# A change to a kernel

A Trainium2 kernel in raw Bass. Each change is traced through the code before it is run; then its result is given, and at the end why.

## The inputs

From the reference program:

~~~python
D_MODEL = 1024
BATCH = 1
SEQ = 256
DEPTH = 1
CTX_LEN = 256
GRID_W = 64
D_MIX = D_MODEL
S5_WIDTH = D_MIX // 2
S5_GROUP = 16
S5_GROUPS = S5_WIDTH // S5_GROUP
S5_STATE = 64
FOURIER_WIDTH = D_MIX - S5_WIDTH
FOURIER_GROUPS = 4
FOURIER_GROUP = FOURIER_WIDTH // FOURIER_GROUPS
PEER_HEADS = 8
PEER_KEYS = 128
PEER_EXPERTS = PEER_KEYS * PEER_KEYS
PEER_TOPK = 16
PEER_DKEY = 256
PEER_HALF = PEER_DKEY // 2
PEER_CHUNK = 128
N_MOD = 6
RMS_EPS = 1e-6
DT_MIN = 1e-3
DT_MAX = 1e-1
POS_BASE = 10000.0
kernel_name = 'hymba_s5_fnet_peer_dit_layer'
_drawn_inputs = setup_inputs
def setup_inputs(seed: int = 0) -> dict:
    key = jax.random.key(seed)
    ks = jax.random.split(key, 32)
    f32 = jnp.float32
    nrm = lambda k, shape, s: jax.random.normal(k, shape, f32) * s
    L, G, N, P = DEPTH, S5_GROUPS, S5_STATE, S5_GROUP
    lam_re = -0.5 + nrm(ks[16], (L, 2, G, N), 0.01)
    lam_im = math.pi * jnp.arange(N, dtype=f32) + nrm(ks[17], (L, 2, G, N), 0.01)
    log_dt = jax.random.uniform(ks[18], (L, 2, G), f32, math.log(DT_MIN), math.log(DT_MAX))
    return {
        'x': nrm(ks[0], (BATCH, SEQ, D_MODEL), 1.0),
        'c': nrm(ks[1], (BATCH, D_MODEL), 1.0),
        'ctx': nrm(ks[2], (BATCH, CTX_LEN, D_MODEL), 1.0),
        'c_ctx': nrm(ks[3], (D_MODEL,), 1.0),
        'w_mod': nrm(ks[4], (L, D_MODEL, N_MOD * D_MODEL), D_MODEL ** -0.5),
        'b_mod': nrm(ks[5], (L, N_MOD * D_MODEL), 0.01),
        'norm1_g': 1.0 + nrm(ks[6], (L, D_MODEL), 0.05),
        'norm2_g': 1.0 + nrm(ks[7], (L, D_MODEL), 0.05),
        'w_in': nrm(ks[8], (L, D_MODEL, D_MIX), D_MODEL ** -0.5),
        'w_out': nrm(ks[9], (L, D_MIX, D_MODEL), D_MIX ** -0.5),
        's5_lam_re': lam_re,
        's5_lam_im': lam_im,
        's5_log_dt': log_dt,
        's5_b_re': nrm(ks[10], (L, 2, G, N, P), (2 * P) ** -0.5),
        's5_b_im': nrm(ks[11], (L, 2, G, N, P), (2 * P) ** -0.5),
        's5_c_re': nrm(ks[12], (L, 2, G, P, N), N ** -0.5),
        's5_c_im': nrm(ks[13], (L, 2, G, P, N), N ** -0.5),
        's5_d': nrm(ks[14], (L, S5_WIDTH), 1.0),
        'w_glu': nrm(ks[15], (L, S5_WIDTH, S5_WIDTH), S5_WIDTH ** -0.5),
        'b_glu': nrm(ks[19], (L, S5_WIDTH), 0.01),
        'w_fourier': nrm(ks[20], (L, FOURIER_GROUPS, FOURIER_GROUP, FOURIER_GROUP), FOURIER_GROUP ** -0.5),
        'peer_w_q': nrm(ks[21], (L, D_MODEL, PEER_HEADS * PEER_DKEY), D_MODEL ** -0.5),
        'peer_sub_keys': nrm(ks[22], (L, PEER_HEADS, 2, PEER_KEYS, PEER_HALF), PEER_HALF ** -0.5),
        'peer_u': nrm(ks[23], (L, PEER_EXPERTS, D_MODEL), D_MODEL ** -0.5),
        'peer_v': nrm(ks[24], (L, PEER_EXPERTS, D_MODEL), 1.0),
        'final_g': 1.0 + nrm(ks[25], (D_MODEL,), 0.05),
    }
def setup_inputs(seed=0):
    import zlib
    import numpy as np
    out = dict(_drawn_inputs(seed))
    spreads = {}
    factors = {}
    for name, (base, spread) in spreads.items():
        noise = np.random.default_rng([zlib.crc32(name.encode()), seed]).standard_normal(out[name].shape)
        drawn = base * np.exp(spread * noise) if base else spread * noise
        out[name] = __import__('jax').numpy.asarray(drawn.astype(out[name].dtype))
    for name, factor in factors.items():
        out[name] = (out[name] * factor).astype(out[name].dtype)
    return out
~~~

## The kernel

This version passes the check below. Parts that the changes do not touch are left out, as marked.

~~~python
from contextlib import ExitStack
import numpy as np
import concourse.bass as bass
from concourse import mybir
P = 128
D = 1024
KD = D // P
SEQ = 256
GRID_W = 64
G, NS, Q = 32, 64, 16
T = 8
C = SEQ // T
SEGS, SEG_LEN = 8, 2 * C // 8
SW = G * Q
FG = 4
HEADS, KEYS, TOPK = 8, 128, 16
SLOTS = 20
NT = SEQ // P
U_RING, V_RING = 8, 8
EPS = 1e-6
ROUND = 12582912.0
TWO_PI = 6.283185
GELU_K = 0.7978845608028654
GELU_C = 0.044715
LOWEST = -3.0e38
V_C, V_CCTX, V_BMOD, V_N1, V_N2, V_BGLU, V_D, V_ROWS = 0, 8, 16, 64, 72, 80, 84, 88
SH1, SC1, G1, SH2, SC2, G2 = range(6)
V_BANKS = (4, 5, 7)
WM_RING = 3
def hybrid_layer(nc, x, c, ctx_in, c_ctx, w_mod, b_mod, norm1_g, norm2_g, w_in, w_out, lam_re, lam_im,
                 log_dt, b_re, b_im, c_re, c_im, d_skip, w_glu, b_glu, w_fourier, peer_w_q, sub_keys,
                 peer_u, peer_v, final_g, pos, small_const, dft_const, parity_const, out, stop=99):
    F = mybir.dt.float32
    U32 = mybir.dt.uint32
    ALU = mybir.AluOpType
    ACT = mybir.ActivationFunctionType
    AX = mybir.AxisListType.X
    stack = ExitStack()
    with stack:
        def sem(name):
            return stack.enter_context(nc.semaphore(name))
        def region(name, cols):
            return stack.enter_context(nc.sbuf_tensor(name, [P, cols], F))
# ... lines 44 to 48 left out
        psum = stack.enter_context(nc.psum_tensor("psum", [P, 8 * 512], F))
        bank = [psum[:, 512 * i:512 * (i + 1)] for i in range(8)]
        wm = [R1[:, 2048 * s:2048 * (s + 1)] for s in range(WM_RING)]
        GC = [R1[:, 6144 + 1024 * r:7168 + 1024 * r].rearrange("p (i n) -> p i n", i=NT) for r in range(2)]
        w_in_s = [R1[:, 8192 + 4096 * z:12288 + 4096 * z].rearrange("p (k n) -> p k n", k=KD) for z in range(2)]
        Vrow = R1[:, 8192:12288].rearrange("p (b a r n) -> p b a r n", b=8, a=2, r=2)
        M = R1[:, 8192:12288].rearrange("p (g n) -> p g n", g=G)
# ... lines 56 to 63 left out
        W = R2[:, :].rearrange("p (g r n) -> p g r n", g=G, r=2)
        Khalf = [[R2[:, 3072 + 512 * (2 * d + h):3584 + 512 * (2 * d + h)].rearrange("p (i n) -> p i n", i=4) for h in range(2)]
                 for d in range(2)]
        KK = R2[:, 1024:1984].rearrange("p (i e q) -> p i e q", i=4, e=15)
# ... lines 68 to 72 left out
        CA = [R3[:, 5120 * r:5120 * (r + 1)].rearrange("p (g s q) -> p g s q", g=G, s=10) for r in range(2)]
# ... lines 74 to 76 left out
        Z = R3[:, 10240:14336]
        ca_scr = R3[:, 14336:15616]
        Us = R3[:, 14336:16384].rearrange("p (g c) -> p g c", g=G)
        VS = Z.rearrange("p (c r g) -> p c r g", c=2 * C, r=2)
# ... lines 81 to 119 left out
        CW = [R4[:, 6400 + 512 * r:6912 + 512 * r] for r in range(2)]
        dtmp = R4[:, 7424:9472]
        S2 = R4[:, 7424:9472].rearrange("p (r g c) -> p r g c", r=2, g=G)
# ... lines 123 to 156 left out
        kk_dram = nc.dram_tensor("kk_dram", [G, Q, 15 * Q], F).ap()
# ... lines 158 to 163 left out
        ca_pool, tab_ready = sem("ca_pool"), sem("tab_ready")
# ... lines 165 to 174 left out
        gg_done, fft_done, y_done, yt_done = sem("gg_done"), sem("fft_done"), sem("y_done"), sem("yt_done")
# ... lines 176 to 188 left out
        scan_step, s2_act, s2_dve = sem("scan_step"), sem("s2_act"), sem("s2_dve")
        f_ready, k_ready, kk_ready = sem("f_ready"), sem("k_ready"), sem("kk_ready")
        cw_ready, gg_ready, mix_f, mix_s5 = sem("cw_ready"), sem("gg_ready"), sem("mix_f"), sem("mix_s5")
# ... lines 192 to 202 left out
            def __init__(self, eng, s):
                self.eng, self.sem, self.n = eng, s, 0
            def step(self, ins):
                ins.then_inc(self.sem, 1)
                self.n += 1
            def after(self):
                self.eng.wait_ge(self.sem, self.n)
            def link(self, ins):
                self.step(ins)
                self.after()
        def query_place(n):
            return (bank[6 + n % 2] if n < HEADS else bank[6])[:, 0:2 * P]
        def projected(i, n):
            return bank[(4, 2)[i] + n // 4][:, P * (n % 4):P * (n % 4 + 1)]
        def score_place(n):
            return (bank[4 + n % 2] if n < HEADS else bank[7])[:, 0:2 * P]
        def wait_alone(eng, s, value, passed):
            eng.wait_ge(s, value)
            if not isinstance(value, int):
                eng.sem_inc(passed, 1)
        def spread(ap, axis, shape):
            return ap.unsqueeze(axis).to_broadcast(shape)
        block = stack.enter_context(nc.Block())
        @block.sync
        def _(sp):
            def load(dst, src, s):
                sp.dma_start(dst, src).then_inc(s, 16)
            load(R5[:, 0:180], small_const, const_in)
            for src, row, rows in ((c, V_C, 8), (c_ctx, V_CCTX, 8), (b_mod, V_BMOD, 48), (norm1_g, V_N1, 8),
# ... lines 232 to 240 left out
            def load_mod(n):
                pair, k = n // KD, n % KD
                if n >= WM_RING:
                    sp.wait_ge(mod_done, n - WM_RING + 1)
                load(wm[n % WM_RING], w_mod[P * k:P * (k + 1), 2 * D * pair:2 * D * (pair + 1)], wm_in[n % WM_RING])
            for n in range(KD):
                load_mod(n)
            for half in range(2):
                load(w_in_s[half], w_in[:, SW * half:SW * (half + 1)].rearrange("(k p) n -> p k n", p=P), win_in[half])
            for n in range(KD, KD + 6):
                load_mod(n)
            sp.wait_ge(w_T, 8)
            sp.wait_ge(ca_pool, 1)
            load(dft, dft_const, dft_in)
            load(parity, parity_const, dft_in)
            load(wf_s.rearrange("p (j n) -> p j n", j=FG), w_fourier.rearrange("j c n -> c j n"), dft_in)
            for n in range(KD + 6, KD + 12):
                load_mod(n)
            sp.wait_ge(kk_ready, 1)
            for i in range(4):
                sp.dma_start(kk_dram[8 * i:8 * i + 8].rearrange("g q n -> (g q) n"),
                             KK[:, i].rearrange("p e q -> p (e q)")).then_inc(kk_out, 16)
            sp.wait_ge(kk_out, 64)
            for t in range(T):
                load(M[Q * t:Q * (t + 1)], kk_dram[:, :, Q * (T - 1 - t):Q * (2 * T - 1 - t)].rearrange("g q n -> q g n"), m_in)
            sp.wait_ge(f_done, 2)
            load(w_glu_s, w_glu.rearrange("(k p) n -> p k n", p=P), glu_in)
            load(xr, x.rearrange("(i p) n -> p i n", p=P), xr_in)
            for n in range(KD + 12, KD + 15):
                load_mod(n)
            sp.wait_ge(gg_done, 4)
            load(posr, pos.rearrange("(i p) n -> p i n", p=P), xr_in)
            sp.wait_ge(s2_act, 1)
            sp.wait_ge(s2_dve, 1)
            load(keys_nat, sub_keys.rearrange("h s k d -> k (h s) d"), keys_in)
            load(w_out_s, w_out.rearrange("(k p) n -> p k n", p=P), wout_in)
            load_mod(3 * KD - 1)
            if stop < 3:
                sp.wait_ge(keys_in, 16)
                return
            sp.wait_ge(y_done, 1)
            sp.wait_ge(glu_done, 1)
            sp.wait_ge(xt_T, 4)
            load(w_q_s[:, 4:8], peer_w_q[D // 2:D].rearrange("(k p) n -> p k n", p=P), wq_first_in)
            sp.wait_ge(mod_done, 3 * KD)
            for cols, s in ((slice(0, 4 * P), wq_first_in), (slice(4 * P, 2 * HEADS * P), wq_in)):
                load(w_q_s[:, 0:4, cols], peer_w_q[0:D // 2, cols].rearrange("(k p) n -> p k n", p=P), s)
            load(fgb, final_g.partition_broadcast(P), fg_in)
            for i in range(NT):
                sp.wait_ge(out_row, i + 1)
                sp.dma_start(out[P * i:P * (i + 1), :], rowA).then_inc(out_done, 16)
            sp.wait_ge(out_done, 16 * NT)
        @block.tensor
        def _(pe):
# ... lines 295 to 314 left out
            def mod_block(n):
                slot, k = n % WM_RING, n % KD
                pe.wait_ge(wm_in[slot], 16 * (n // WM_RING + 1))
                if n == 0:
                    pe.wait_ge(cact_ready, 1)
                    pe.wait_ge(rows_cleared, 1)
                if k == 0 and n:
                    pe.wait_ge(mrow_ready, n // KD)
                for j in range(4):
                    last = nc.tensor.matmul(bank[6][32 * j:32 * j + 2, :], cact[:, k:16:8],
                                            wm[slot][:, 512 * j:512 * (j + 1)], start=(k == 0), stop=(k == KD - 1))
                last.then_inc(mod_done, 1)
            def mod_transpose(pair):
                pe.wait_ge(mrow_ready, pair + 1)
                if pair:
                    pe.wait_ge(mod_read, 2 * pair)
                else:
                    pe.wait_ge(par_ready, 1)
                for m in range(4):
                    last = nc.tensor.transpose(bank[7][:, P * m:P * (m + 1)], mrow[pair][:, P * m:P * (m + 1)], ident)
                last.then_inc(modT_done, 1)
# ... lines 336 to 350 left out
            def w_transpose(ready, count, tmp, first):
                pe.wait_ge(ready, count)
                if count > 1:
                    pe.wait_ge(w_ready, 4 * (count - 1) - (2 if first == 4 else 0))
                elif first == 4:
                    pe.wait_ge(bb_ready, 1)
# ... lines 357 to 364 left out
            def z_tile(tt):
                for k in range(KD):
                    last = nc.tensor.matmul(bank[tt][:, :], hT[:, k, P * tt:P * (tt + 1)], w_in_s[0][:, k, :],
                                            start=(k == 0), stop=(k == KD - 1))
                last.then_inc(z_done, 1)
            def u_transpose():
                pe.wait_ge(zg_act, 1)
                pe.wait_ge(zg_dve, 1)
                pe.wait_ge(z_evac, 4)
                for g in range(G):
                    last = nc.tensor.transpose(bank[g // 8][:, 2 * C * (g % 8):2 * C * (g % 8 + 1)],
                                               Z[64:128, P * g:P * (g + 1)], ident[64:128, 64:128])
                    if g % 8 == 7:
                        last.then_inc(u_T, 1)
            def v_rows(b):
                if b >= 4:
                    pe.wait_ge(vr_ready[b % 2], (b - 4) // 2 + 1)
                for a in range(2):
                    for h in range(2):
                        g = 4 * b + 2 * a + h
                        last = nc.tensor.matmul(bank[b % 4][64 * h:64 * (h + 1), 2 * P * a:2 * P * (a + 1)],
                                                Us[:, g, :], W[:, g, :, :].rearrange("p r n -> p (r n)"), start=True, stop=True)
                last.then_inc(vr_done, 1)
            def v_transpose(b):
                pe.wait_ge(vr_ready[b % 2], b // 2 + 1)
                if b >= len(V_BANKS):
                    pe.wait_ge(vs_act, b - len(V_BANKS) + 1)
                    pe.wait_ge(vs_dve, b - len(V_BANKS) + 1)
                for a in range(2):
                    for r in range(2):
                        at = 2 * P * r + P * a
                        last = nc.tensor.transpose(bank[V_BANKS[b % len(V_BANKS)]][:, at:at + P],
                                                   Vrow[:, b, a, r, :], ident)
                last.then_inc(v_done, 1)
            def v_products():
                pe.wait_ge(u_ready, 4)
                pe.wait_ge(w_ready, 16)
                v_rows(0)
                v_rows(1)
                for b in range(8):
                    v_transpose(b)
                    if b < 6:
                        v_rows(b + 2)
# ... lines 408 to 415 left out
            pe.wait_ge(w_ready, 16)
            for n in range(KD, KD + 3):
                mod_block(n)
            u_transpose()
            v_products()
            if stop < 2:
                return
            for n in range(KD + 3, KD + 6):
                mod_block(n)
            pe.wait_ge(vs_act, 8)
            pe.wait_ge(vs_dve, 8)
            pe.wait_ge(ca_ready, 1)
            pe.wait_ge(ca_pool, 1)
            for i in range(4):
                for h in range(2):
                    for d in range(2):
                        rows, first = slice(64 * d, 64 * (d + 1)), 2 * d
                        at = 2 * P * (i % 2) + P * h
                        for r in range(2):
                            for j in range(4):
                                g = 8 * i + 2 * j
                                last = nc.tensor.matmul(bank[2 + 2 * d + i // 2][32 * j:32 * (j + 1), at:at + P],
                                                        Bb[r][rows, g:g + 2, :].rearrange("p g q -> p (g q)"),
                                                        CA[r][rows, g + h, first:first + T, :].rearrange("p s q -> p (s q)"),
                                                        start=(r == 0), stop=(r == 1))
            last.then_inc(k_done, 1)
            for n in range(KD + 6, KD + 9):
# ... lines 443 to 455 left out
            for r, m in enumerate((cosC, sinC)):
                nc.tensor.matmul(bank[4 + r][:, :], m, wf_s, start=True, stop=True).then_inc(cw_done, 1)
            mod_transpose(1)
            pe.wait_ge(f_ready, 2)
            pe.wait_ge(cw_ready, 2)
            for r in range(2):
                for i in range(NT):
                    for j in range(FG):
                        last = nc.tensor.matmul(bank[2 * r + i][:, P * j:P * (j + 1)], fT[:, j, P * i:P * (i + 1)],
                                                CW[r][:, P * j:P * (j + 1)], start=True, stop=True)
                    last.then_inc(gg_done, 1)
            pe.wait_ge(m_in, T * 16)
            pe.wait_ge(s2_act, 1)
            pe.wait_ge(s2_dve, 1)
            for i in range(8):
                for r in (None, 0, 1):
                    for j in range(4):
                        g = 8 * j + i
                        o = bank[2 + i // 4][C * j:C * (j + 1), P * (i % 4):P * (i % 4 + 1)]
                        if r is None:
                            nc.tensor.matmul(o, Us[:, g, C:2 * C], M[:, g, :], start=True, stop=False)
                        else:
                            last = nc.tensor.matmul(o, S2[:, r, g, :], CA[r][:, g, 1:1 + T, :].rearrange("p s q -> p (s q)"),
                                                    start=False, stop=(r == 1))
            last.then_inc(y_done, 1)
            pe.wait_ge(y_act, 1)
            pe.wait_ge(y_dve, 1)
            for j in range(4):
                for t in range(T):
                    last = nc.tensor.transpose(bank[2 + j][:, C * t:C * (t + 1)], Yc[C * j:C * (j + 1), t, :],
                                               ident[C * j:C * (j + 1), C * j:C * (j + 1)])
            last.then_inc(yt_done, 1)
            pe.wait_ge(gg_ready, 4)
            for j in range(FG):
                for n, (r, i) in enumerate(((0, 0), (0, 1), (1, 0), (1, 1))):
                    last = nc.tensor.matmul(bank[j // 2][:, SEQ * (j % 2):SEQ * (j % 2 + 1)],
                                            GC[r][:, i, P * j:P * (j + 1)], (cosL, nsinL)[r][:, i, :],
                                            start=(n == 0), stop=(n == 3))
                if j % 2:
                    last.then_inc(fft_done, 1)
            pe.wait_ge(g2y_ready, 1)
            pe.wait_ge(glu_in, 16)
            for n in range(4):
                for k in range(4):
                    last = nc.tensor.matmul(bank[4 + n // 2][:, SEQ * (n % 2):SEQ * (n % 2 + 1)],
# ... lines 501 to 516 left out
            def out_projection(i, first, last_n):
                for n in range(first, last_n):
                    for k in range(KD):
                        last = nc.tensor.matmul(projected(i, n),
                                                w_out_s[:, k, P * n:P * (n + 1)], mixT[:, k, P * i:P * (i + 1)],
                                                start=(k == 0), stop=(k == KD - 1))
                if last_n == KD:
                    last.then_inc(o_done, 1)
# ... lines 525 to 542 left out
            def rows_of_h2(i):
                pe.wait_ge(kt_ready, 4)
                for k in range(KD):
                    last = nc.tensor.transpose(bank[2 * i + k // 4][:, P * (k % 4):P * (k % 4 + 1)], h2T[:, k, :], ident)
                last.then_inc(h2_pd, 1)
            def queries(i, h):
                n = HEADS * i + h
                if n >= 2:
                    pe.wait_ge(q_ready, n - 1 if n < HEADS else n)
                for s in range(2):
                    for k in range(KD):
                        at = 2 * P * h + P * s
                        last = nc.tensor.matmul(query_place(n)[:, P * s:P * (s + 1)],
                                                w_q_s[:, k, at:at + P], h2T[:, k, :], start=(k == 0), stop=(k == KD - 1))
                last.then_inc(q_done, 1)
            def scores(i, h):
                n = HEADS * i + h
                pe.wait_ge(q_ready, n + 1)
                if n >= 2:
                    pe.wait_ge(s_ready, n - 1 if n < HEADS else n)
                for s in range(2):
                    last = nc.tensor.matmul(score_place(n)[:, P * s:P * (s + 1)],
                                            qT[:, h % 2, s, :], kT[:, 2 * h + s, :], start=True, stop=True)
                last.then_inc(s_done, 1)
# ... lines 567 to 594 left out
            def add_up(h_at, h, first, last_head):
                for j in range(TOPK):
                    pe.wait_ge(diag_ready, h_at * TOPK + (j + 1))
                    pe.wait_ge(v_in[j % V_RING], h_at * 32 + 16 * (j // V_RING + 1))
                    for b in range(2):
                        last = nc.tensor.matmul(bank[4 + b][:, :], diag[:, j % 8, :], Vring[:, j % V_RING, 512 * b:512 * (b + 1)],
                                                start=(first and j == 0), stop=(last_head and j == TOPK - 1))
                    last.then_inc(v_used, 1)
            def row_of_x1(i):
                pe.wait_ge(s_ready, 2 * HEADS)
                if i:
                    pe.wait_ge(out_row, 1)
                for k in range(KD):
                    last = nc.tensor.transpose(bank[6 + k // 4][:, P * (k % 4):P * (k % 4 + 1)],
                                               x1T[:, k, P * i:P * (i + 1)], ident)
                last.then_inc(x1r_done, 1)
# ... lines 611 to 633 left out
        def _(dve):
# ... lines 635 to 654 left out
            A_, B_, C_ = dtmp[:, 128:768], dtmp[:, 768:1408], ptmp[:, 0:640]
# ... lines 656 to 724 left out
            def mean_square(n, total, cols):
                v.tensor_scalar(ms[:, 0:cols], total, 1.0 / D, EPS, ALU.mult, ALU.add).then_inc(ms_ready, 1)
            def inverse_root(n, out_, cols):
                m, r, q = ms[:, 0:cols], root[:, 0:cols], newton[:, 0:cols]
                dve.wait_ge(root_ready, n)
                ch.link(v.reciprocal(r, r))
                ch.link(v.tensor_tensor(q, r, r, ALU.mult))
                ch.link(v.tensor_tensor(q, q, m, ALU.mult))
                ch.link(v.tensor_scalar(q, q, -0.5, 1.5, ALU.mult, ALU.add))
                ch.link(v.tensor_tensor(out_, r, q, ALU.mult))
# ... lines 735 to 744 left out
            def mod_out(pair):
                dve.wait_ge(modT_done, pair + 1)
                for a in range(2):
                    part = 2 * pair + a
                    src = bank[7][:, :].rearrange("p (m a j x) -> p a j m x", m=4, a=2, j=2)[:, a, :, :, 0:2]
                    bias = vecT[:, V_BMOD + KD * part:V_BMOD + KD * (part + 1)].rearrange("p (j m) -> p j m", j=2)
                    v.tensor_tensor(modS[:, part].rearrange("p (j m) w -> p j m w", j=2), src,
                                    spread(bias, 3, [P, 2, 4, 2]), ALU.add).then_inc(mod_read, 1)
# ... lines 753 to 791 left out
            def z_permute():
                for side in range(2):
                    dve.wait_ge(zc_in[side], 32)
                src = Z[0:64, :].rearrange("p (t g q) -> p g t q", t=T, g=G)
                dst = Z[64:128, :].rearrange("p (g t q) -> p g t q", g=G, t=T)
                v.tensor_copy(dst[:, 0:16], src[:, 0:16]).then_inc(zg_dve, 1)
            def v_backward():
                dve.wait_ge(u_T, 4)
                for b in range(8):
                    if b % 2 == 0:
                        dve.wait_ge(vr_done, b + 2)
                        v.tensor_copy(Vrow[:, b + 1].rearrange("p a r n -> p (a r n)"), bank[(b + 1) % 4][:, :]).then_inc(vr_ready[1], 1)
                    dve.wait_ge(v_done, b + 1)
                    src = bank[V_BANKS[b % len(V_BANKS)]][64:128, :].rearrange("p (r g s c) -> p g r s c", g=4, r=2, s=2)
                    dst = VS[64:128].rearrange("p (s c) r g -> p g r s c", s=2)[:, 4 * b:4 * b + 4]
                    for r in range(2):
                        last = v.tensor_copy(dst[:, :, r], src[:, :, r, :, ::-1])
                    last.then_inc(vs_dve, 1)
            def advance(prev, cur, table, scr, base):
                n = cur.shape[1] if len(cur.shape) == 3 else 1
                shape = [P, 2] + list(cur.shape[1:])
                tab = table if n == 1 else spread(table, 2, shape)
                v.tensor_tensor(scr, spread(prev, 1, shape), tab, ALU.mult).then_inc(scan_step, 1)
                dve.wait_ge(scan_step, base + 1)
                v.tensor_tensor(cur, cur, scr[:, 0], ALU.add).then_inc(scan_step, 1)
                dve.wait_ge(scan_step, base + 2)
                w = "p n (r g) -> p n r g" if n > 1 else "p (r g) -> p r g"
                c4, s4 = cur.rearrange(w, r=2), scr[:, 1].rearrange(w, r=2)
                swapped = s4[:, :, ::-1] if n > 1 else s4[:, ::-1]
                v.tensor_tensor(c4, c4, swapped, ALU.add).then_inc(scan_step, 1)
                dve.wait_ge(scan_step, base + 3)
            z_permute()
            ca_batch(4)
            v_backward()
            if stop < 2:
                return
            dve.wait_ge(vs_act, 8)
            dve.wait_ge(vs_dve, 8)
            seg = VS.rearrange("p (s j) r g -> p s j (r g)", s=SEGS)
            a8 = A8.rearrange("p k r g -> p k (r g)")
            scr_seg = scan_scr[0][:, 0:2 * SEGS * 64].rearrange("p (k s x) -> p k s x", k=2, s=SEGS)
            scr_one = scan_scr[0][:, 0:128].rearrange("p (k x) -> p k x", k=2)
            powers = scan_tab.rearrange("p k j r g -> p k j (r g)")
            with dve.Fori(1, SEG_LEN) as j:
                advance(seg[:, :, bass.ds(j - 1, 1)][:, :, 0], seg[:, :, bass.ds(j, 1)][:, :, 0], a8, scr_seg, (j - 1) * 3)
            steps = 3 * (SEG_LEN - 1)
            dve.wait_ge(tab_ready, 1)
            with dve.Fori(1, SEGS) as s:
                advance(seg[:, bass.ds(s - 1, 1)][:, 0, SEG_LEN - 1], seg[:, bass.ds(s, 1)][:, 0, SEG_LEN - 1],
                        powers[:, :, SEG_LEN - 1], scr_one, (s - 1) * 3 + steps)
            steps += 3 * (SEGS - 1)
            for s in range(SEGS // 2, SEGS):
                n = SEG_LEN - 1
                scr = scan_scr[s % 2][:, 0:2 * n * 64].rearrange("p (k j x) -> p k j x", k=2, j=n)
                cur = seg[:, s, 0:n]
                v.tensor_tensor(scr, spread(spread(seg[:, s - 1, n], 1, [P, n, 64]), 1, [P, 2, n, 64]), powers[:, :, 0:n], ALU.mult).then_inc(scan_step, 1)
                dve.wait_ge(scan_step, steps + 1)
                v.tensor_tensor(cur, cur, scr[:, 0], ALU.add).then_inc(scan_step, 1)
                dve.wait_ge(scan_step, steps + 2)
                c4, s4 = (z.rearrange("p j (r g) -> p j r g", r=2) for z in (cur, scr[:, 1]))
                v.tensor_tensor(c4, c4, s4[:, :, ::-1], ALU.add).then_inc(scan_step, 1)
                steps += 3
            dve.wait_ge(scan_step, steps)
            for r in range(2):
                last = v.tensor_copy(S2[64:128, r], VS[64:128, C - 1:2 * C - 1, r][:, ::-1, :].rearrange("p c g -> p g c"))
# ... lines 857 to 882 left out
            def residual(i):
                at = slice(P * i, P * (i + 1))
                dve.wait_ge(o_done, i + 1)
                dve.wait_ge(xt_ready, 4)
                dve.wait_ge(mod_read, 4)
                for n in range(KD):
                    last = v.scalar_tensor_tensor(x1T[:, n, at], projected(i, n),
                                                  modS[:, G1, n, 0:1], x1T[:, n, at], ALU.mult, ALU.add)
                last.then_inc(x1_ready, 1)
            def norm_two(i):
                at = slice(P * i, P * (i + 1))
                dve.wait_ge(ss_done, i + 1)
                mean_square(2 + i, bank[6][:, 0:1], 1)
                inverse_root(2 + i, inv[:, 0:1], 1)
                v.tensor_scalar(diag2, ident, inv[:, 0:1], None, ALU.mult).then_inc(diag2_ready, 1)
                dve.wait_ge(invb_done, i + 1)
                ch.link(v.tensor_tensor(h2T[:, :, :], spread(bank[6][:, P:2 * P], 1, [P, KD, P]), x1T[:, :, at], ALU.mult))
                for k in range(KD):
                    last = v.tensor_scalar(h2T[:, k, :], h2T[:, k, :], Gn2[:, k:k + 1], modS[:, SH2, k, 0:1], ALU.mult, ALU.add)
                last.then_inc(h2_ready, 1)
            def top_k(n, h, base):
                k = [0]
                def link(ins, wait=True):
                    ins.then_inc(dve_step, 1)
                    k[0] += 1
                    if wait:
                        wait_alone(dve, dve_step, base + k[0], dve_passed)
# ... lines 910 to 947 left out
                def link(ins, wait=True):
                    ins.then_inc(dve_step, 1)
                    k[0] += 1
                    if wait:
                        wait_alone(dve, dve_step, base + k[0], dve_passed)
# ... lines 953 to 1035 left out
        def _(act):
# ... lines 1037 to 1053 left out
            for r in range(2):
                a.copy(Cs[r].rearrange("p g q -> p (g q)"), bank[2 + r][:, :]).then_inc(cs_ready, 1)
            act.wait_ge(xc_in, 16)
            for tt in range(4):
                if tt == 2:
                    act.wait_ge(x_pos, 1)
                if tt:
                    act.wait_ge(ss_ready, tt)
                a.activation(junk, (xc if tt < 2 else xl)[:, tt % 2, :], ACT.Square, accum_out=ss[:, tt:tt + 1]).then_inc(ss_ready, 1)
            def square_root(n, cols):
                act.wait_ge(ms_ready, n)
                a.activation(root[:, 0:cols], ms[:, 0:cols], ACT.Sqrt).then_inc(root_ready, 1)
            def mod_rows(pair):
                act.wait_ge(mod_done, KD * (pair + 1))
                a.copy(mrow[pair], bank[6][:, :]).then_inc(mrow_ready, 1)
            square_root(1, 4)
            for k in range(1, KD, 2):
                act.wait_ge(x_T, k + 1)
                a.copy(hT[:, k, :], bank[k % 4][:, :]).then_inc(hraw_act, 1)
            mod_rows(0)
            act.wait_ge(gn1_ready, 1)
# ... lines 1075 to 1079 left out
            def w_out_of_psum(n, g0):
                act.wait_ge(w_T, n + 1)
                for r in range(2):
                    a.copy(W[:, g0:g0 + 4, r, :], bank[(6 if n % 2 else 4) + r][:, :].rearrange("p (g n) -> p g n", g=4)).then_inc(w_ready, 1)
            def z_out(tt):
                act.wait_ge(z_done, tt + 1)
                a.copy(zrow[tt], bank[tt][:, :]).then_inc(z_evac, 1)
                act.wait_ge(z_evac, tt + 1)
                lo = C * (tt // 2) + 16 * (tt % 2)
                act.dma_start(Z[lo:lo + 16, :].rearrange("c (t n) -> c t n", t=T), zrow[tt]).then_inc(zc_in[tt // 2], 16)
            def z_permute():
                for side in range(2):
                    act.wait_ge(zc_in[side], 32)
                src = Z[0:64, :].rearrange("p (t g q) -> p g t q", t=T, g=G)
                dst = Z[64:128, :].rearrange("p (g t q) -> p g t q", g=G, t=T)
                a.copy(dst[:, 16:32], src[:, 16:32]).then_inc(zg_act, 1)
            for tt in range(4):
                z_out(tt)
# ... lines 1098 to 1100 left out
            for b in range(4):
                act.wait_ge(u_T, b + 1)
                a.copy(Us[:, 8 * b:8 * (b + 1), :], bank[b][:, :].rearrange("p (g c) -> p g c", g=8)).then_inc(u_ready, 1)
            for b in range(8):
                if b % 2 == 0:
                    act.wait_ge(vr_done, b + 1)
                    a.copy(Vrow[:, b].rearrange("p a r n -> p (a r n)"), bank[b % 4][:, :]).then_inc(vr_ready[0], 1)
                act.wait_ge(v_done, b + 1)
                src = bank[V_BANKS[b % len(V_BANKS)]][0:64, :].rearrange("p (r g c) -> p g r c", g=4, r=2)
                for r in range(2):
                    last = a.copy(VS[0:64, :, r, 4 * b:4 * b + 4].rearrange("p c g -> p g c"), src[:, :, r, :])
                last.then_inc(vs_act, 1)
            if stop < 2:
                return
            act.wait_ge(dft_in, 3 * 16)
            act.wait_ge(k_done, 1)
            for d in (1, 0):
                for h in range(2):
                    for b in range(2):
                        src = bank[2 + 2 * d + b][:, :].rearrange("p (i h n) -> p i h n", i=2, h=2)[:, :, h]
                        a.activation(Khalf[d][h][:, 2 * b:2 * b + 2], src, ACT.Copy, scale=parity[:, h:h + 1]).then_inc(k_ready, 1)
            mod_rows(1)
            act.wait_ge(ca_ready, 1)
            act.wait_ge(ca_pool, 1)
            for b in range(2):
                act.wait_ge(f_done, b + 1)
                a.copy(fT[:, 2 * b:2 * b + 2, :], bank[b][:, :].rearrange("p (j n) -> p j n", j=2)).then_inc(f_ready, 1)
            for r in range(2):
                act.wait_ge(cw_done, r + 1)
                a.copy(CW[r], bank[4 + r][:, :]).then_inc(cw_ready, 1)
            for r in range(2):
                for i in range(NT):
                    act.wait_ge(gg_done, 2 * r + i + 1)
                    if r == 0 and i == 0:
                        act.wait_ge(modT_done, 2)
                    a.copy(GC[r][:, i, :], bank[2 * r + i][:, :]).then_inc(gg_ready, 1)
            act.wait_ge(scan_step, 3 * (SEG_LEN - 1 + SEGS - 1 + SEGS // 2))
            for r in range(2):
                last = a.copy(S2[0:64, r], VS[0:64, C - 1:2 * C - 1, r].rearrange("p c g -> p g c"))
            last.then_inc(s2_act, 1)
            act.wait_ge(y_done, 1)
            a.copy(Yc.rearrange("p t (i q) -> p i t q", q=Q)[:, 0:4],
                   bank[2][:, :].rearrange("p (i t q) -> p i t q", i=4, t=T)).then_inc(y_act, 1)
            act.wait_ge(yt_done, 1)
            for j in range(2):
                last = a.copy(gA[:, j, :].rearrange("p (c t) -> p c t", t=T),
                              bank[2 + j][:, 0:SEQ].rearrange("p (t c) -> p c t", t=T))
            last.then_inc(yn_act, 1)
            act.wait_ge(yn_act, 1)
            act.wait_ge(yn_dve, 1)
            a.activation(gB, gA, ACT.Square).then_inc(y_sq, 1)
            act.wait_ge(y_arg, 1)
            a.activation(gB, gB, ACT.Tanh).then_inc(y_th, 1)
            for b in range(2):
                act.wait_ge(fft_done, b + 1)
                a.copy(mixT[:, 4 + 2 * b:6 + 2 * b, :], bank[b][:, :].rearrange("p (j n) -> p j n", j=2)).then_inc(mix_f, 1)
            act.wait_ge(glu_done, 1)
            for n in range(4):
# ... lines 1159 to 1168 left out
            def squares(i):
                act.wait_ge(x1_ready, i + 1)
                if i:
                    act.wait_ge(q_done, HEADS)
                a.activation(h2T[:, :, :], x1T[:, :, P * i:P * (i + 1)], ACT.Square).then_inc(sq_ready, 1)
            def query_out(n):
                act.wait_ge(q_done, n + 1)
                if n >= 2:
                    act.wait_ge(s_done, n - 1)
                w = n % 2
                a.copy(qT[:, w], query_place(n).rearrange("p (s n) -> p s n", s=2)).then_inc(q_ready, 1)
            def scores_out(n):
                act.wait_ge(s_done, n + 1)
                if n == 0:
                    act.wait_ge(mix_s5, 1)
                if n >= HEADS:
                    act.wait_ge(idx_ready, n - HEADS + 1)
                a.copy(sc[:, n % HEADS], score_place(n).rearrange("p (s n) -> p s n", s=2)).then_inc(s_ready, 1)
            def softmax_exp(n):
                wait_alone(act, top_ready, n + 1, act_passed)
                eh = e_all[:, bass.ds(n * TOPK, TOPK)]
                a.activation(eh, eh, ACT.Exp, accum_out=esum[:, bass.ds(n, 1)]).then_inc(exp_ready, 1)
            def gelu_tanh(n):
                act.wait_ge(garg_ready, n + 1)
                a.activation(gth, garg, ACT.Tanh).then_inc(gth_ready, 1)
            def diagonals(n):
                wait_alone(act, wgt_ready, n + 1, act_passed)
                for j in range(TOPK):
                    if not (isinstance(n, int) and n == 0 and j < 8):
                        wait_alone(act, v_used, n * TOPK + (j - 7), act_passed)
                    a.activation(diag[:, j % 8, :], ident, ACT.Copy, scale=wgt[:, bass.ds(n * TOPK + j, 1)]).then_inc(diag_ready, 1)
            def row_squares(i):
                act.wait_ge(y_row, i + 1)
                a.activation(rowA, rowB, ACT.Square, accum_out=ss[:, 0:1]).then_inc(fin_ss, 1)
# ... lines 1203 to 1205 left out
            for b in range(4):
                act.wait_ge(keys_T, b + 1)
                a.copy(kT[:, 4 * b:4 * b + 4, :], bank[b][:, :].rearrange("p (h n) -> p h n", h=4)).then_inc(kt_ready, 1)
            square_root(2, 1)
            query_out(0)
# ... lines 1211 to 1248 left out
        def _(pool):
            g_ = nc.gpsimd
            ch = Chain(pool, pool_step)
            pool.wait_ge(pw_ready, 2)
            pool.wait_ge(bb_ready, 1)
            w4 = [P, 4, T, Q]
            for n in range(4):
                g0 = 16 + 4 * n
                if n:
                    pool.wait_ge(w_T, 2 * n)
                for r in range(2):
                    ta, tb = (ptmp[:, 1024 * r + 512 * z:1024 * r + 512 * z + 512].rearrange("p (g t q) -> p g t q", g=4, t=T) for z in range(2))
                    pr, pi = (spread(Pw[z][:, 10:18, g0:g0 + 4].rearrange("p s g -> p g s"), 3, w4) for z in range(2))
                    b0, b1 = (spread(Bb[z][:, g0:g0 + 4, :], 2, w4) for z in range(2))
                    ch.step(g_.tensor_tensor(ta, pr, (b0, b1)[r], ALU.mult))
                    ch.link(g_.tensor_tensor(tb, pi, (b1, b0)[r], ALU.mult))
                    last = g_.tensor_tensor(ta, ta, tb, (ALU.subtract, ALU.add)[r])
                    if r == 0:
                        ch.step(last)
                ch.after()
                last.then_inc(wt_pool, 1)
            pool.wait_ge(cs_ready, 2)
            pool.wait_ge(w_T, 8)
            c4 = [P, 4, 10, Q]
            ta, tb = (ptmp[:, 640 * z:640 * z + 640].rearrange("p (g s q) -> p g s q", g=4, s=10) for z in range(2))
            for n in range(5, 8):
                g0 = 4 * n
                pr, pi = (spread(Pw[z][:, 0:10, g0:g0 + 4].rearrange("p s g -> p g s"), 3, c4) for z in range(2))
                c0, c1 = (spread(Cs[z][:, g0:g0 + 4, :], 2, c4) for z in range(2))
                ch.step(g_.tensor_tensor(ta, pr, c0, ALU.mult))
                ch.link(g_.tensor_tensor(tb, pi, c1, ALU.mult))
                ch.link(g_.tensor_tensor(CA[0][:, g0:g0 + 4], ta, tb, ALU.subtract))
                ch.step(g_.tensor_tensor(ta, pr, c1, ALU.mult))
                ch.link(g_.tensor_tensor(tb, pi, c0, ALU.mult))
                ch.link(g_.tensor_tensor(ta, ta, tb, ALU.add))
                last = g_.tensor_scalar(CA[1][:, g0:g0 + 4].rearrange("p g s q -> p (g s q)"), ptmp[:, 0:640], -1.0, None, ALU.mult)
                if n == 7:
                    last.then_inc(ca_pool, 1)
                else:
                    ch.link(last)
            if stop < 2:
                return
            pool.wait_ge(v_done, 8)
            re, im = scan_tab[:, 0, :, 0], scan_tab[:, 1, :, 0]
            ch.step(g_.tensor_copy(re[:, 0], A8[:, 0, 0]))
            ch.link(g_.tensor_copy(im[:, 0], A8[:, 1, 0]))
            n = 1
            while n < SEG_LEN:
                shape = [P, n, G]
                t0, t1 = (R2[:, 128 * z:128 * z + G * n].rearrange("p (n g) -> p n g", n=n) for z in range(2))
                xr_, xi_, yr_, yi_ = re[:, 0:n], im[:, 0:n], spread(re[:, n - 1], 1, shape), spread(im[:, n - 1], 1, shape)
                for out_, a0, a1, b0, b1, op in ((re, xr_, yr_, xi_, yi_, ALU.subtract), (im, xr_, yi_, xi_, yr_, ALU.add)):
# ... lines 1301 to 1306 left out
            back, fwd = ([x.rearrange("p i (e q) -> p i e q", e=T) for x in Khalf[d]] for d in (1, 0))
            pool.wait_ge(k_ready, 4)
            ch.step(g_.tensor_tensor(KK[:, :, 0:T, :], back[0], back[1], ALU.add))
            pool.wait_ge(k_ready, 8)
            ch.step(g_.tensor_tensor(KK[:, :, T:2 * T - 1, :], fwd[0][:, :, 1:T], fwd[1][:, :, 1:T], ALU.add))
            ch.link(g_.tensor_tensor(Ktmp, fwd[0][:, :, 0], fwd[1][:, :, 0], ALU.add))
            ch.link(g_.tensor_tensor(KK[:, :, T - 1, :], KK[:, :, T - 1, :], Ktmp, ALU.add))
            g_.tensor_tensor(KK[:, :, T - 1, :], KK[:, :, T - 1, :], dE, ALU.add).then_inc(kk_ready, 1)
            pool.wait_ge(xr_in, 2 * 16)
            g_.tensor_tensor(xr[:, :, :], xr[:, :, :], posr[:, :, :], ALU.add).then_inc(xr_ready, 1)
            if stop < 3:
                return
            def fetch_indices(n, to, copies):
                wait_alone(pool, idx_ready, n + 1, pool_passed)
                g_.tensor_copy(to, idx_all[:, bass.ds(n * TOPK, TOPK)]).then_inc(idx_copied, 1)
                wait_alone(pool, idx_copied, copies, pool_passed)
            def gather(dst, table, idx, s):
                pool.indirect_dma_start(dst, None, table, bass.IndirectOffsetOnAxis(ap=idx, axis=0)).then_inc(s, 16)
            def gather_u(n, w, j):
                gather(Uring[:, j % U_RING, :], peer_u, idx_u[:, w, j:j + 1], u_in[j % U_RING])
            def gather_v(n, w, j):
                gather(Vring[:, j % V_RING, :], peer_v, idx_v[:, w, j:j + 1], v_in[j % V_RING])
            def both(n, w):
                fetch_indices(n + 1, idx_u[:, 1 - w, :], 2 * n + 2)
                fetch_indices(n, idx_v[:, w, :], 2 * n + 3)
                for j in range(TOPK):
                    wait_alone(pool, u_used, (n + 1) * TOPK + (j - (U_RING - 1)), pool_passed)
                    gather_u(n + 1, 1 - w, j)
                    if not (isinstance(n, int) and n == 0 and j < V_RING):
                        wait_alone(pool, v_used, n * TOPK + (j - (V_RING - 1)), pool_passed)
                    gather_v(n, w, j)
            pool.wait_ge(y_done, 1)
            fetch_indices(0, idx_u[:, 0, :], 1)
            for j in range(TOPK):
                if j >= U_RING:
                    wait_alone(pool, u_used, j - (U_RING - 1), pool_passed)
                gather_u(0, 0, j)
            pool.wait_ge(o_done, NT)
            both(0, 0)
            with pool.Fori(1, 2 * HEADS - 3, 2) as m:
# ... lines 1347 to 1352 left out
            for j in range(TOPK):
                wait_alone(pool, v_used, (last + 1) * TOPK + (j - (V_RING - 1)), pool_passed)
                gather_v(last + 1, 1, j)
_IN_ORDER = ["x", "c", "ctx", "c_ctx", "w_mod", "b_mod", "norm1_g", "norm2_g", "w_in", "w_out", "s5_lam_re",
             "s5_lam_im", "s5_log_dt", "s5_b_re", "s5_b_im", "s5_c_re", "s5_c_im", "s5_d", "w_glu", "b_glu",
             "w_fourier", "peer_w_q", "peer_sub_keys", "peer_u", "peer_v", "final_g"]
_VIEWS = {"x": (SEQ, D), "c": (8, P), "ctx": (SEQ, D), "c_ctx": (8, P), "w_mod": (D, 6 * D), "b_mod": (48, P),
# ... lines 1360 to 1364 left out
def shape_constants():
# ... lines 1366 to 1370 left out
    col = np.tile(np.arange(GRID_W, dtype=f32), rows)[:, None] * omega
# ... lines 1372 to 1379 left out
    small[:, 164:180] = np.tile(np.eye(Q), (8, 1))
# ... lines 1381 to 1389 left out
def kernel(**inputs):
# ... lines 1391 to 1396 left out
    for n, a in [(n, arrays[n]) for n in _IN_ORDER] + list(constants.items()):
        arrays["in_" + n] = a
        args.append(nc.dram_tensor("in_" + n, a.shape, mybir.dt.float32, kind="ExternalInput").ap())
    arrays = {n: a for n, a in arrays.items() if n.startswith("in_")}
    args.append(nc.dram_tensor("out", (SEQ, D), mybir.dt.float32, kind="ExternalOutput").ap())
# ... lines 1402 to 1405 left out
~~~

## The check

Each version is built for the chip and then run in the instruction-level simulator with its race detector on. The run must end, and the outputs must be finite and agree with the reference within bounds. A version can fail by a data race, a semaphore race, a deadlock, NaN or inf, wrong values, a read of memory that it has not written, or a refusal by the build. The simulator fills memory that was never written with NaN and refuses most reads of bytes that still belong to an earlier tile.

## Change 1, to the kernel above

~~~diff
--- before.py
+++ after.py
@@ -250,7 +250,7 @@
             for n in range(KD, KD + 6):
                 load_mod(n)
             sp.wait_ge(w_T, 8)
-            sp.wait_ge(ca_pool, 1)
+            sp.wait_ge(ca_pool, 3)
             load(dft, dft_const, dft_in)
             load(parity, parity_const, dft_in)
             load(wf_s.rearrange("p (j n) -> p j n", j=FG), w_fourier.rearrange("j c n -> c j n"), dft_in)
@@ -425,8 +425,9 @@
             pe.wait_ge(vs_act, 8)
             pe.wait_ge(vs_dve, 8)
             pe.wait_ge(ca_ready, 1)
-            pe.wait_ge(ca_pool, 1)
             for i in range(4):
+                if i >= 2:
+                    pe.wait_ge(ca_pool, (1, 3)[i - 2])
                 for h in range(2):
                     for d in range(2):
                         rows, first = slice(64 * d, 64 * (d + 1)), 2 * d
@@ -465,6 +466,7 @@
                                                 CW[r][:, P * j:P * (j + 1)], start=True, stop=True)
                     last.then_inc(gg_done, 1)
             pe.wait_ge(m_in, T * 16)
+            pe.wait_ge(gg_ready, 4)
             pe.wait_ge(s2_act, 1)
             pe.wait_ge(s2_dve, 1)
             for i in range(8):
@@ -485,7 +487,6 @@
                     last = nc.tensor.transpose(bank[2 + j][:, C * t:C * (t + 1)], Yc[C * j:C * (j + 1), t, :],
                                                ident[C * j:C * (j + 1), C * j:C * (j + 1)])
             last.then_inc(yt_done, 1)
-            pe.wait_ge(gg_ready, 4)
             for j in range(FG):
                 for n, (r, i) in enumerate(((0, 0), (0, 1), (1, 0), (1, 1))):
                     last = nc.tensor.matmul(bank[j // 2][:, SEQ * (j % 2):SEQ * (j % 2 + 1)],
@@ -832,14 +833,13 @@
             scr_seg = scan_scr[0][:, 0:2 * SEGS * 64].rearrange("p (k s x) -> p k s x", k=2, s=SEGS)
             scr_one = scan_scr[0][:, 0:128].rearrange("p (k x) -> p k x", k=2)
             powers = scan_tab.rearrange("p k j r g -> p k j (r g)")
-            with dve.Fori(1, SEG_LEN) as j:
-                advance(seg[:, :, bass.ds(j - 1, 1)][:, :, 0], seg[:, :, bass.ds(j, 1)][:, :, 0], a8, scr_seg, (j - 1) * 3)
+            for j in range(1, SEG_LEN):
+                advance(seg[:, :, j - 1], seg[:, :, j], a8, scr_seg, 3 * (j - 1))
             steps = 3 * (SEG_LEN - 1)
             dve.wait_ge(tab_ready, 1)
-            with dve.Fori(1, SEGS) as s:
-                advance(seg[:, bass.ds(s - 1, 1)][:, 0, SEG_LEN - 1], seg[:, bass.ds(s, 1)][:, 0, SEG_LEN - 1],
-                        powers[:, :, SEG_LEN - 1], scr_one, (s - 1) * 3 + steps)
-            steps += 3 * (SEGS - 1)
+            for s in range(1, SEGS):
+                advance(seg[:, s - 1, SEG_LEN - 1], seg[:, s, SEG_LEN - 1], powers[:, :, SEG_LEN - 1], scr_one, steps)
+                steps += 3
             for s in range(SEGS // 2, SEGS):
                 n = SEG_LEN - 1
                 scr = scan_scr[s % 2][:, 0:2 * n * 64].rearrange("p (k j x) -> p k j x", k=2, j=n)
@@ -1121,10 +1121,14 @@
                         a.activation(Khalf[d][h][:, 2 * b:2 * b + 2], src, ACT.Copy, scale=parity[:, h:h + 1]).then_inc(k_ready, 1)
             mod_rows(1)
             act.wait_ge(ca_ready, 1)
-            act.wait_ge(ca_pool, 1)
+            act.wait_ge(ca_pool, 3)
             for b in range(2):
                 act.wait_ge(f_done, b + 1)
                 a.copy(fT[:, 2 * b:2 * b + 2, :], bank[b][:, :].rearrange("p (j n) -> p j n", j=2)).then_inc(f_ready, 1)
+            act.wait_ge(scan_step, 3 * (SEG_LEN - 1 + SEGS - 1 + SEGS // 2))
+            for r in range(2):
+                last = a.copy(S2[0:64, r], VS[0:64, C - 1:2 * C - 1, r].rearrange("p c g -> p g c"))
+            last.then_inc(s2_act, 1)
             for r in range(2):
                 act.wait_ge(cw_done, r + 1)
                 a.copy(CW[r], bank[4 + r][:, :]).then_inc(cw_ready, 1)
@@ -1134,10 +1138,6 @@
                     if r == 0 and i == 0:
                         act.wait_ge(modT_done, 2)
                     a.copy(GC[r][:, i, :], bank[2 * r + i][:, :]).then_inc(gg_ready, 1)
-            act.wait_ge(scan_step, 3 * (SEG_LEN - 1 + SEGS - 1 + SEGS // 2))
-            for r in range(2):
-                last = a.copy(S2[0:64, r], VS[0:64, C - 1:2 * C - 1, r].rearrange("p c g -> p g c"))
-            last.then_inc(s2_act, 1)
             act.wait_ge(y_done, 1)
             a.copy(Yc.rearrange("p t (i q) -> p i t q", q=Q)[:, 0:4],
                    bank[2][:, :].rearrange("p (i t q) -> p i t q", i=4, t=T)).then_inc(y_act, 1)
@@ -1272,6 +1272,8 @@
             c4 = [P, 4, 10, Q]
             ta, tb = (ptmp[:, 640 * z:640 * z + 640].rearrange("p (g s q) -> p g s q", g=4, s=10) for z in range(2))
             for n in range(5, 8):
+                if n > 5:
+                    pool.wait_ge(ca_pool, n - 5)
                 g0 = 4 * n
                 pr, pi = (spread(Pw[z][:, 0:10, g0:g0 + 4].rearrange("p s g -> p g s"), 3, c4) for z in range(2))
                 c0, c1 = (spread(Cs[z][:, g0:g0 + 4, :], 2, c4) for z in range(2))
@@ -1282,10 +1284,7 @@
                 ch.link(g_.tensor_tensor(tb, pi, c0, ALU.mult))
                 ch.link(g_.tensor_tensor(ta, ta, tb, ALU.add))
                 last = g_.tensor_scalar(CA[1][:, g0:g0 + 4].rearrange("p g s q -> p (g s q)"), ptmp[:, 0:640], -1.0, None, ALU.mult)
-                if n == 7:
-                    last.then_inc(ca_pool, 1)
-                else:
-                    ch.link(last)
+                last.then_inc(ca_pool, 1)
             if stop < 2:
                 return
             pool.wait_ge(v_done, 8)
~~~

### Trace

1. The hunks in order.
 - SP: the wait before the `dft`, `parity` and `wf_s` loads goes from `ca_pool` 1 to 3.
 - PE kernel products: the single `ca_pool` wait before the loop becomes 1 at i=2 and 3 at i=3. It touches CA and banks 2 to 5.
 - PE: `pe.wait_ge(gg_ready, 4)` moves from before the Fourier matmuls to before the y matmuls (banks 2 and 3).
 - DVE: two `Fori` loops become Python loops over `seg`, `scan_scr` and `scan_step`.
 - ACT: `ca_pool` 3 before the fT copies. The S2[0:64] copy with `s2_act` moves from after the GC copies to before the CW copies.
 - Pool: each of n=5,6,7 increments `ca_pool`. The next trip waits on it instead of linking through `pool_step`.

2. Pool loop. Trip n=5: no new wait, the last instruction increments `ca_pool` to 1. Trip n=6 waits `n - 5` = 1, then writes ta and tb in ptmp[0:1280]. Trip n=7 waits 2 and its last instruction makes 3. Can n=6 overwrite ptmp while n=5's `tensor_scalar` still reads ptmp[0:640]? A real wait is wanted here. `pool.wait_ge(ca_pool, n - 5)` is attached to that very instruction's completion. The two earlier `ch.link(last)` calls vanish, but `Chain` counts only its own steps, so `self.n` stays equal to what was issued through it. CA[0]'s write is also linked before ta is rewritten within a trip. No hole here.

3. Who waits on `ca_pool`? Final value 3. Printed waits: SP 3, ACT 3, PE 1 and 3, Pool 1 and 2. Each increment comes from one engine, and increment k+1 is issued only after value k was seen. A threshold of 2 or 3 therefore cannot be met by a later trip standing in for an earlier one. Whether an omitted line still waits for `ca_pool` 1 in the old sense cannot be seen.

4. PE products. `CA[r][rows, g + h, ...]` with g = 8i + 2j. For i=0, groups 0 to 7; i=1, 8 to 15; i=2, 16 to 23; i=3, 24 to 31. Pool's n=5 makes groups 20 to 23, n=6 makes 24 to 27, n=7 makes 28 to 31. DVE does `ca_batch(4)`, groups 16 to 19, and `ca_ready` stays before the loop; its increment is in omitted lines. `(1, 3)[i - 2]` gives 1 at i=2 (groups through 23) and 3 at i=3 (through 31). Does the operand slice reach past the named group? `Bb[r][rows, g:g + 2]` is not made by this Pool loop, and CA's index is g+h with h at most 1, so i=2 stops at 22+1 = 23. The split matches exactly.

5. Banks for i=0 and 1, which may now start before Pool ends: `bank[2 + 2 * d + i // 2]` gives 2 and 4. Prior readers are the Vrow copies (banks 0 to 3) and the VS copies (4, 5, 7) on ACT and DVE. Each precedes the final `vs_act` or `vs_dve` increment on its strict FIFO queue, and PE still waits both at 8. Pool cannot touch PSUM, so its wait protected no bank access of Pool's own.

6. DVE loops. SEG_LEN = 64//8 = 8, SEGS = 8. First loop: j=1 uses base 0, j=4 base 9, j=7 base 18, ending at 21. `seg[:, :, j - 1]` has shape [128, 8, 64], as the former double indexing had, so n=8 and `scr_seg` [128, 2, 8, 64] fits. `steps` = 21. Second loop: s=1 base 21, s=4 base 30, s=7 base 39, ending at 42. Here `seg[:, s - 1, 7]` is [128, 64], the two-dimensional case with n=1, and `scr_one` is [128, 2, 64]. `steps` is passed before it is raised by 3. Then four more trips give 54, and the next wait is `steps + 1` = 43 in the first of them. Counts agree with ACT's 3*(7+7+4) = 54. The three waits inside `advance` still guard each read after write.

7. ACT S2 move: is there a cycle? ACT now stops at `scan_step` 54 before making `cw_ready`. DVE needs `vs_act` 8 and `vs_dve` 8 (both earlier) and `tab_ready`. Pool's path to the table printed here starts with `v_done` 8; lines 1301 to 1306 are omitted. Nothing visible on that path needs `cw_ready`, `gg_ready` or `s2_act`. PE blocks at `cw_ready` 2, but its k, f and modulation work on which Pool's kk and `mod_rows(1)` depend is issued before. SP needs `gg_done` 4 only for posr, which follows. `kk_ready` needs `k_ready` 8, which ACT gives before the new stop. No cycle in view.

8. Does the earlier S2 write hit live bytes? S2 is R4[7424:9472]; CW is R4[6400:7424] and ends where S2 starts. Buffers left out (fT, wf_s, cosC) could lie anywhere. However, DVE writes S2[64:128] in the same columns straight after `dve.wait_ge(scan_step, steps)`, with no wait for `gg_done`. Any 128-partition operand of the CW or GG matmuls there would already be unordered with that write. dtmp shares the columns, but its DVE users precede the scan on the same queue and ACT waits for that scan's end. The source VS[0:64] is complete at 54. The remaining exposure is a buffer only on partitions 0 to 63, and none is printed.

9. What did `s2_act` imply that it now does not? Formerly it followed the four GC copies, which read banks 0 to 3. The y matmuls write banks 2 and 3 with `start=True`. Without a replacement wait, PE would overwrite bank 2 or 3 while ACT reads it. `pe.wait_ge(gg_ready, 4)` now stands ahead of those matmuls. GC copy 4 is from bank 3 and ACT is FIFO, so all four are finished. That moved wait closes the riskiest point, and the later Fourier matmuls keep its protection because it is earlier on the same queue.

10. The other reader of `s2_act` is SP, ahead of `keys_nat` and `w_out_s`. Could those loads land on something the GC copies or CW protected? SP has already waited `gg_done` 4. PE reached it after `cw_ready` 2 and after `mod_transpose(1)`, and matmuls finish in program order, so reads of CW, fT and mrow are over. GC itself is read by the Fourier matmuls after y, which SP never waited for, so it could not have been the overlapped buffer. VS on both halves is consumed once `s2_act` and `s2_dve` are up.

11. `gg_ready` earlier on PE: ACT's GC copies need `gg_done` 1 to 4 and `modT_done` 2, all issued by PE before the wait. ACT's next wait, `y_done`, comes after GC. No new cycle.

12. SP and ACT at `ca_pool` 3: the former value 1 meant all three batches, and 3 now means the same. So `dft` and fT still come after Pool's last access to ptmp, Cs and Pw. Pool does not depend on either load before the third increment.

13. Weighing: every count, bank and removed ordering is replaced. The riskiest new access is the y matmul on banks 2 and 3 after an earlier `s2_act`, closed by the moved `gg_ready` wait. Residual doubt lies in omitted waits on `ca_pool` or `s2_act` and in the omitted R4 layout. The forecast is that the version should pass.

Verdict before the run: it passes the check (chance of passing: 90 in 100).

### Result

The version passed the check.

## Why change 1 passed

A near version failed with a data race:

~~~text
PsumBankConflict: PSUM bank conflict (core 0): Activation READ(psum) and the earlier PE WRITE(psum) both use PSUM bank 2, partitions 0-31, and nothing orders them: the earlier instruction is PE instruction #539 and engine Activation is only synchronized with PE instructions through #530.
Prior Instruction I-796 :  PE Matmult out=[dt.float32@psum_set+1024:[[4096, 32], [1, 128]]] in=[dt.float32@R3_set+16:[[16384, 128], [1, 128]], dt.float32@R4_set+7424:[[11520, 128], [1, 32]]] start_tensor_calc=False stop_tensor_calc=False tile_size=(128, 32) tile_position=(0, 0) 
[cut]
~~~

From that version to this one:

~~~diff
--- before.py
+++ after.py
@@ -467,4 +467,5 @@
                     last.then_inc(gg_done, 1)
             pe.wait_ge(m_in, T * 16)
+            pe.wait_ge(gg_ready, 4)
             pe.wait_ge(s2_act, 1)
             pe.wait_ge(s2_dve, 1)
@@ -487,5 +488,4 @@
                                                ident[C * j:C * (j + 1), C * j:C * (j + 1)])
             last.then_inc(yt_done, 1)
-            pe.wait_ge(gg_ready, 4)
             for j in range(FG):
                 for n, (r, i) in enumerate(((0, 0), (0, 1), (1, 0), (1, 1))):
~~~

The weakest point is the handover of PSUM banks 2 and 3 from the Fourier products to the y products. ACT reads `bank[2 * r + i]`, banks 0 to 3, into `GC`. In the kernel before the change, the S2 copy that increments `s2_act` came after those four copies on ACT, so PE's `pe.wait_ge(s2_act, 1)` covered them too. The change moves the S2 copy ahead of them, and `s2_act` no longer says anything about the `GC` reads. The moved `pe.wait_ge(gg_ready, 4)` now stands before the y matmuls and restores the order.

The near version waits for `gg_ready` only after the y work. Its message names PE #539 writing bank 2, partitions 0-31, with operands at R3+16 and R4+7424. These are `CA[0]` from its second step and `S2`, so this is a y product. ACT is synchronized only through #530, likely the third `gg_done`: four bank 3 products, four `M` products, then #539. The ACT reader is cut off, likely the `GC` copy of bank 2.

The deciding rule is in the message: two engines may not use one bank and quadrant unordered. The PSUM page of the Trainium skill states the same hazard for the chip. The chip was not run.

The trace in hindsight. The forecast was right. Step 9 decided it: it named what `s2_act` used to imply, the banks 2 and 3, and the wait that replaces it, and the near version's message confirms that hazard. Recounted: `scan_step` reaches 21, 42 and 54; `ca_pool` reaches 3; Pool's groups are 20 to 31. Step 4's groups from `ca_batch(4)`, step 7's table path and step 8's remaining R4 layout rested on left-out lines. The pass settles in the simulator the doubts about a cycle, an overlap in R4 and an unseen `ca_pool` wait.

To carry over. When a copy that signals a semaphore is moved ahead of other work on its engine, list what every waiter on that semaphore also gained from that earlier work. Check that another wait covers those PSUM banks before their next write.
